# A change to a kernel

A Trainium2 kernel in raw Bass. Each change is traced through the code before it is run; then its result is given, and at the end why.

## The inputs

From the reference program:

~~~python
D_MODEL = 1024
BATCH = 1
SEQ = 512
DEPTH = 1
N_META = 16
EPS = 1e-6
D_FF = 2816
MLA_HEADS = 8
MLA_Q_RANK = 256
MLA_KV_RANK = 128
MLA_NOPE = 64
MLA_ROPE = 32
MLA_V = 64
ROPE_THETA = 10000.0
Q_BLOCK = 128
GDN_HEADS = 8
GDN_DK = 64
GDN_DV = 64
CONV_K = 4
CHUNK = 64
SPLITS = (MLA_Q_RANK, MLA_KV_RANK, MLA_ROPE,
          GDN_HEADS * GDN_DK, GDN_HEADS * GDN_DK, GDN_HEADS * GDN_DV,
          GDN_HEADS, GDN_HEADS, GDN_HEADS * GDN_DV,
          D_MODEL, D_MODEL)
D_IN = sum(SPLITS)
GDN_CONV_CH = 2 * GDN_HEADS * GDN_DK + GDN_HEADS * GDN_DV
HEAD_DIM = 64
D_MIX = D_MODEL
A_HEADS = D_MIX // 2 // HEAD_DIM
A_KV = A_HEADS // 4
B_HEADS = D_MIX // 2 // HEAD_DIM
B_KV = B_HEADS // 4
D_A = A_HEADS * HEAD_DIM
D_B = B_HEADS * HEAD_DIM
KV_A = A_KV * HEAD_DIM
KV_B = B_KV * HEAD_DIM
N_HEADS_TOTAL = A_HEADS + B_HEADS
SWA_WINDOW = 128
ATTN_BLOCK = 128
CMP_LEN = 32
CMP_STRIDE = 16
CMP_HIDDEN = 256
SEL_LEN = 64
SEL_TOPK = 16
NSA_WINDOW = 512
NSA_Q_CHUNK = 32
def setup_inputs(seed=0):
    out = dict(first_inputs(seed))
    for name, value in second_inputs(seed + 1).items():
        if name != "x":
            out[name + "_2"] = value
    return out
def setup_inputs(seed=0):
    import zlib
    import numpy as np
    out = dict(_drawn_inputs(seed))
    spreads = {}
    factors = {'ffn1_norm': 5.821,
     'mix_norm': 4.563,
     'q_norm': 8.0,
     'kv_norm': 8.0,
     'gdn_norm': 7.908,
     'ffn2_norm': 7.483,
     'final_norm': 2.902,
     'b_ada_2': 8.0,
     'norm_gain_2': 5.818,
     'b_nsa_gate_2': 8.0,
     'q_gain_a_2': 8.0,
     'k_gain_a_2': 8.0,
     'sinks_2': 49.783,
     'q_gain_b_2': 8.0,
     'k_gain_cmp_2': 8.0,
     'k_gain_sel_2': 8.0,
     'k_gain_win_2': 8.0,
     'cmp_pos_k_2': 8.0,
     'cmp_pos_v_2': 3.282,
     'w_cmp_k1_2': 5.766,
     'w_cmp_k2_2': 5.322,
     'rel_bias_2': 4.322}
    for name, (base, spread) in spreads.items():
        noise = np.random.default_rng([zlib.crc32(name.encode()), seed]).standard_normal(out[name].shape)
        drawn = base * np.exp(spread * noise) if base else spread * noise
        out[name] = __import__('jax').numpy.asarray(drawn.astype(out[name].dtype))
    for name, factor in factors.items():
        out[name] = (out[name] * factor).astype(out[name].dtype)
    return out
~~~

## The kernel

This version passes the check below. Parts that the changes do not touch are left out, as marked.

~~~python
import math
from contextlib import ExitStack
import numpy as np
import concourse.bass as bass
from concourse import mybir
P = 128
D_MODEL, SEQ, N_META, D_FF = 1024, 512, 16, 2816
EPS = 1e-6
KD = D_MODEL // P
T1 = N_META + SEQ
HT = T1 // 2
NH = 8
FJ = D_FF // P
FHALF = FJ // 2
PIECE = 4 * P
FP = 272
QT = SEQ // P
CH = 64
NCH = (T1 + 48) // CH
PAD = NCH * CH - T1
NU = 4 * NCH
# ... lines 22 to 25 left out
NCMP = 31
# ... lines 27 to 35 left out
START = {}
_n = 0
for _name, _c, _ in STREAM:
    START[_name] = _n
# ... lines 40 to 61 left out
def build(nc, io):
# ... lines 63 to 65 left out
    def sem(name):
        return ctx.enter_context(nc.semaphore(name))
# ... lines 68 to 70 left out
    def size(shape):
        n = 4
        for s in shape[1:]:
            n *= s
        return (n + 31) // 32 * 32
# ... lines 76 to 93 left out
    NSINK = place("NSINK", [P, NH])
    SNK = place("SNK", [P, 2 * NH])
    KEEP = place("KEEP", [P, T1])
    arena = top[0]
    SIZES = {}
    def region(start, *items):
        off, out = start, []
        for name, shape, dtype in items:
            out.append(at(name, shape, dtype, off))
            off += size(shape)
            assert off <= 229344, (name, off)
        return out + [off]
    U3 = [P, NU, CH]
    UH, UL, a_u = region(arena, ("UH", [P, KD, T1], f32r), ("UL", [P, KD, T1], f32r))
    UHS, ULS, a_v = region(arena, ("UHS", [P, KD, SEQ], f32r), ("ULS", [P, KD, SEQ], f32r))
    a_v += 1024
    RSTD, SQ, _ = region(a_u, ("RSTD", [P, T1], f32), ("SQ", [P, KD, T1], f32))
    FH, FL, SNAP, SX, TANH1, SILU1, GF1, GH, GL, _ = region(
        arena, ("FH", [P, 7, 4, FP], f32r), ("FL", [P, 7, 4, FP], f32r), ("SNAP", [P, 4, HT], f32),
# ... lines 113 to 121 stand in the diff
        ("ADA", [P, 2, D_MODEL], f32), ("SILUC", [P, D_MODEL], f32), ("JUNK", [P, D_MODEL], f32),
        ("SILUT", [P, D_MODEL], f32))
    GHS, GLS, _ = region(a_u + size([P, T1]) + size([P, 48]), ("GHS", [P, FHALF, SEQ], f32r), ("GLS", [P, FHALF, SEQ], f32r))
    REV = TAB[0:16, TABS["oh"]:TABS["oh"] + 383]
    NROW = NCH * CH
# ... lines 127 to 129 left out
    RQ, RK, _ = region(a_u + 8 * size([P, T1]) + size([P, 3, T1]), ("RQ", [P, T1], f32), ("RK", [P, T1], f32))
    ROT, a_rot = region(a_u + 4 * size([P, T1]), ("ROT", [P, 4, SEQ], f32))
    KROT = PR
    QH, KH, a_qk = region(arena, ("QH", [96, NH, SEQ], f32), ("KH", [96, NH, T1], f32))
# ... lines 134 to 139 left out
    CHM, _ = region(a_qk, ("CHM", [P, 2, P], f32r))
# ... lines 141 to 144 left out
    GSQ, _ = region(a_tr - size([P, 8, T1]), ("GSQ", [P, 8, T1], f32))
    TR, a_prc = region(a_tr, ("TR", [40, 4, NROW], f32))
    EU, _ = region(a_tr, ("EU", U3, f32))
    PRC, GPB, _ = region(a_prc, ("PRC", [P, 12, NROW], f32), ("GPB", [P, NU], f32))
# ... lines 149 to 155 left out
    VTANH, _ = region(arena + 2 * size(U3), ("VTANH", [P, 4, T1], f32))
# ... lines 157 to 160 left out
    VN, _ = region(a_qk + 3 * size(U3), ("VN", [P, 2, 4, CH], f32))
    UL2, UH2, _ = region(a_prc + 12 * size([P, NROW]) - 2 * size([P, KD, SEQ]), ("UL2", [P, KD, SEQ], f32r),
                         ("UH2", [P, KD, SEQ], f32r))
    GOH, GOL, OSQ, OR, ZT, _ = region(
# ... lines 165 to 172 left out
    W1K, _ = region(a_v + 13 * size([P, SEQ]), ("W1K", [P, 16, 256], f32))
    W1V, _ = region(a_oc - size([P, QT, SEQ]) - size([P, 16, 256]), ("W1V", [P, 16, 256], f32))
    XP, _ = region(a_oc - size([P, QT, SEQ]), ("XP", [P, 2, 16, 64], f32))
    HTN, HCT, _ = region(a_oc, ("HTN", [P, 256], f32), ("HCT", [P, 256], f32))
    CPT, _ = region(a_oc, ("CPT", [NCMP, 2, NH, P], f32))
# ... lines 178 to 181 left out
    KSQ, KRS, BONR, PSH, PSL, _ = region(a_psq, ("KSQ", [P, 32], f32), ("KRS", [P, 32], f32), ("BONR", [P, P], f32r),
                                         ("PSH", [P, 2, SEQ], f32r), ("PSL", [P, 2, SEQ], f32r))
    PSQ, PRS = (TAB[:, TABS[x]:TABS[x] + 2 * SEQ].rearrange("p (a b) -> p a b", a=2) for x in ("cos", "lvl"))
    CPB, _ = region(a_v, ("CPB", [P, 4 * NH, NCMP], f32))
    YH, YL, _ = region(arena, ("YH", [P, KD, SEQ], f32r), ("YL", [P, KD, SEQ], f32r))
    PB2, PTS2, NM2, RS2, RI2, NMF, YW, _ = region(
# ... lines 188 to 190 left out
    OB, YF, _ = region(a_v, ("OB", [P, SEQ], f32), ("YF", [P, SEQ], f32))
# ... lines 192 to 228 left out
    def load_h(eng, i):
        ks = slice(i * KD // 2, (i + 1) * KD // 2)
        eng.dma_start(H[:, ks, :], io["h"][ks].rearrange("k p t -> p k t")).then_inc(h_ld[i], 16)
# ... lines 232 to 238 left out
    mm_done, evac = sem("chunk_multiplied"), sem("chunk_evacuated")
# ... lines 240 to 275 left out
        "merge_gates_ready", "merged_ready", "merged_hi", "merged_lo"))
# ... lines 277 to 285 stand in the diff
    sink_s = sem("sink_shifted")
# ... lines 287 to 289 left out
        "q_rows_spread", "exponents_shifted"))
# ... lines 291 to 298 stand in the diff
    U0, I0, G0 = 4 * NH, 4 * QT, QT
# ... lines 300 to 311 left out
    def stream(eng, name, body, straight=False, first=0):
        n0, count = START[name], COUNT[name]
        at_ = ORDER.index(name)
        after = chunk_width(ORDER[at_ + 1], 0) if at_ + 1 < len(ORDER) else 0
        head = 2 if n0 == 0 else first
        def one(j):
            n = n0 + j
            body(n, j, n // 2, n % 2, chunk_width(name, (j + 1) % 2) if j + 1 < count else after)
        if straight:
            head = count
        for j in range(head):
            one(j)
        trips = (count - head - 1) // 2
        if trips > 1:
            with eng.Fori(0, trips) as i:
                for s in range(2):
                    n = n0 + head + s
                    body(2 * i + n, 2 * i + head + s, i + n // 2, n % 2,
                         chunk_width(name, (head + s + 1) % 2))
            done = head + 2 * trips
        else:
            done = head
        for j in range(done, count):
            one(j)
# ... lines 336 to 339 left out
    SQUARED = sum(1 + KD // wide for _, wide in SUMMED.values())
    def token_half(half):
        return slice(N_META + HS * half, N_META + HS * (half + 1))
    def last_down(f, half, j):
        return f == 1 and half == 1 and isinstance(j, int) and j == KD - 1
# ... lines 345 to 348 left out
    def parts(v):
# ... lines 350 to 361 stand in the diff
        return isinstance(n, int) and n in SEVEN
    def ends_run(n):
        return n + 1 not in SEVEN
    def piece_source(n, i):
        kind, at_ = PIECES[i]
        return RAW[:, n % 2, at_ * PIECE:(at_ + 1) * PIECE] if kind == "raw" else SX[:, :]
    def piece_place(t, n, i):
        where = RING[(7 * (n - SEVEN_FIRST[n]) + i) % 8]
        return t[:, where // 4, where % 4 * PIECE:(where % 4 + 1) * PIECE]
    def piece_free(eng, n, i):
        q = 7 * (n - SEVEN_FIRST[n]) + i
        if q < 8:
            eng.wait_ge(mm_done, SEVEN_FIRST[n] - (1 if q < 4 else 0))
        else:
            eng.wait_ge(p_mm, 7 * SEVEN[SEVEN_FIRST[n]] + q - 7)
    def place_free(eng, n):
        if isinstance(n, int) and n - 1 in SEVEN:
            eng.wait_ge(p_mm, 7 * SEVEN[n - 1] + 2)
        elif isinstance(n, int) and n - 2 in SEVEN:
            eng.wait_ge(p_mm, 7 * SEVEN[n - 2] + 7)
        elif not isinstance(n, int) or n >= 2:
            eng.wait_ge(mm_done, n - 1)
# ... lines 384 to 399 left out
    def head_pairs():
        out = []
        for qi in range(QT):
            for b, kind in enumerate(("A", "sel", "win")):
                for j in range(4):
                    first = max(qi - 1, 0) if kind == "A" else 0
# ... lines 406 to 435 left out
    def _(sp):
        sp.dma_start(COL[:, :], io["cols"]).then_inc(col_ld, 16)
        for i in range(2):
            sp.dma_start(first_half(RAW, i), io["f1u0"][0].rearrange("p (a b) -> p a b", a=2)[
                :, :, i * KD // 2 * P:(i + 1) * KD // 2 * P]).then_inc((w0_ld, raw_ld[0])[i], 16)
        load_h(sp, 1)
        sp.dma_start(TAB[:, 0:TABS["cos"]], io["tabs"][:, 0:TABS["cos"]]).then_inc(ones_ld, 16)
        def load(name):
            def body(n, j, turn, slot, nxt):
                if isinstance(n, int) and n == 0:
                    return
                if isinstance(n, int) and n - 2 in SEVEN:
                    sp.wait_ge(p_lo, 7 * SEVEN[n - 2] + 7)
                elif not isinstance(n, int) or n >= 2:
                    sp.wait_ge(lo_rdy, n)
                w = chunk_width(name, (n - START[name]) % 2 if isinstance(n, int) else
# ... lines 452 to 457 stand in the diff
            return body
        def spread_rows():
            sp.wait_ge(gt_d, 6)
            sp.dma_start(io["rows"][0], RW[B8, 0, :]).then_inc(row_st, 16)
            sp.dma_start(io["rows"][1], RW[A8, 1, :]).then_inc(row_st, 16)
            sp.wait_ge(row_st, 32)
            for i, (t, landed) in enumerate(((EU, kx_ld), (QX, qx_ld))):
                if i:
                    sp.wait_ge(kn_ps, 4)
                for p in range(2):
                    sp.dma_start(pair_rows(t)[CH * p:CH * (p + 1), :, :],
                                 bass.AP(io["rows"].tensor, (NH * i + p) * NROW, [[0, CH], [2 * NROW, 4], [1, NROW]]))\
# ... lines 470 to 479 left out
        for j in range(4):
            sp.wait_ge(evac, n0 + j + 1)
            sp.dma_start(io["out"][2 * j:2 * j + 2].rearrange("k p t -> p k t"),
                         H[:, 2 * j:2 * j + 2, N_META:T1]).then_inc(out_st, 16)
        sp.wait_ge(out_st, 64)
    @block.gpsimd
    def _(pool):
        G2, G1 = nc.gpsimd.tensor_tensor, nc.gpsimd.tensor_scalar
        def raw_piece(n, at_):
            return RAW[:, n % 2, at_ * PIECE:(at_ + 1) * PIECE]
# ... lines 490 to 508 stand in the diff
        G2(form(3), form(0), form(7), ALU.subtract).then_inc(fs_rdy, 1)
        pool.wait_ge(fd_rdy, 1)
        pool.wait_ge(fs_rdy, 1)
        lower_sums(SEVEN_RUNS[0][0])
        pool.wait_ge(fd_rdy, 2)
        G2(form(6), form(2), form(1), ALU.subtract).then_inc(fs_rdy, 1)
        for run in SEVEN_RUNS:
            for n in run:
                if SEVEN[n]:
                    lower_sums(n)
                whole_sums(n)
        pool.wait_ge(rev_rdy, 1)
        for x, n in enumerate(REV_AT):
            pool.wait_ge(evac, n)
            rows = slice(x * P // len(REV_AT), (x + 1) * P // len(REV_AT))
            pool.dma_start(io["rev"][:, rows, 0:383], REV.unsqueeze(1).to_broadcast([16, P // len(REV_AT), 383]))\
                .then_inc(rev_st, 16)
        pool.dma_start(io["rev0"].unsqueeze(1), REV[:, 0:1]).then_inc(rev_st, 16)
        pool.wait_ge(rot_rdy, 1)
        for h in (2, 6, 3, 7):
            rows = slice(32 * (h % 4), 32 * (h % 4) + 32)
            G2(QH[CH:96, h, :], ROT[rows, h // 4, :], ROT[rows, 2 + h // 4, :], ALU.add).then_inc(px_d, 1)
# ... lines 531 to 535 left out
        for b in range(NB):
            G2(units(EU, b), units(EU, b), decay(b), ALU.subtract).then_inc(px_d, 1)
# ... lines 538 to 541 left out
        for b in range(NB):
            G2(units(IX, b), units(QX, b), decay(b), ALU.subtract).then_inc(px_d, 1)
# ... lines 544 to 546 left out
        for b in range(NB):
            pool.wait_ge(px_d, 23 + b)
            G2(units(IX, b), units(IX, b), over(tab("mlater", 0, CH), UB), ALU.add).then_inc(px_d, 1)
        pool.wait_ge(cv_t, 12)
        for t in range(4):
            G2(VTANH[:, t, :], VTANH[:, t, :], PRC[:, 8 + t, PAD:], ALU.mult).then_inc(px_d, 1)
        for t in range(4):
            pool.wait_ge(px_d, 35 + t)
            G2(PRC[:, 8 + t, PAD:], PRC[:, 8 + t, PAD:], VTANH[:, t, :], ALU.add).then_inc(cv_s, 1)
        for x, k in enumerate((3, 4, 5, 6, 7, 0, 1, 2)):
# ... lines 557 to 566 left out
            G2(UL2[:, k, :], gained, UH2[:, k, :].bitcast(f32), ALU.subtract).then_inc(ul_rdy, 1)
        pool.wait_ge(evac, START["wo"] + 1)
        pool.dma_start(SILUC[:, :], io["c"].partition_broadcast(P)).then_inc(c_ld, 16)
        for s in range(2):
            pool.dma_start(ADA[:, s, :], io["ada"][s]).then_inc(ada_ld[s], 16)
        with pool.Fori(1, 12) as i:
            for s in range(2):
                pool.wait_ge(ada_used, 2 * i + s - 1)
                pool.dma_start(ADA[:, s, :], io["ada"][2 * i + s]).then_inc(ada_ld[s], 16)
        pool.wait_ge(ss_done, TURN[5])
        pool.dma_start(W1V[:, :, :], io["w1v"]).then_inc(w1_ld, 16)
        pool.dma_start(W1K[:, :, :], io["w1k"]).then_inc(w1_ld, 16)
        pool.dma_start(W2C[:, :, :, :], io["w2"]).then_inc(w1_ld, 16)
        pool.wait_ge(rev_st, 16 * len(REV_AT) + 16)
        pool.wait_ge(cmp_m, 1)
# ... lines 582 to 605 left out
    def _(pe):
        mm = nc.tensor.matmul
        def mm3(out, slot, c, hi, lo, first, last, w=P):
# ... lines 609 to 697 left out
        def ffn(f, c0, w):
            hi, lo = parts(3 * f)
            gh, gl = hidden(f)
            for half in range(2):
# ... lines 702 to 726 left out
                def down(n, j, turn, slot, nxt):
# ... lines 728 to 1133 left out
        def merge(n, j, turn, slot, nxt):
# ... lines 1135 to 1147 left out
            last.then_inc(mm_done, 1)
        stream(pe, "mg", merge)
        def outward(hi, lo):
            def body(n, j, turn, slot, nxt):
# ... lines 1152 to 1159 left out
                last.then_inc(mm_done, 1)
# ... lines 1161 to 1164 left out
        for half in range(2):
            for c in range(2):
# ... lines 1167 to 1183 left out
                        mm(PS[:, 3, 0:SEQ], ONES, GF[:, 0, 0:SEQ], start=True, stop=True).then_inc(ss_done, 1)
# ... lines 1185 to 1191 stand in the diff
                    last = mm(PS[CH * kv:CH * (kv + 1), 6, 0:256], XP[:, kv, lp, :], w1[:, lp, :], start=lp == 0,
# ... lines 1193 to 1204 stand in the diff
                       HC[:, m, g * 32:g * 32 + NCMP], start=m == 0, stop=m == 1)
                for m in range(2):
                    last = mm(PS[0:NCMP, 7, CH * g:CH * (g + 1)], HC[:, 2 + m, g * 32:g * 32 + NCMP],
# ... lines 1208 to 1218 stand in the diff
                c = NCMP * (4 * qi + h % 4)
                last = mm(PS[:, 6 + h // 4, c:c + NCMP], P2[rows, 2 + h % 4, P * qi:P * (qi + 1)],
                          KCF[rows, 0:NCMP], start=True, stop=True)
# ... lines 1222 to 1228 stand in the diff
                last = nc.tensor.transpose(PS[0:NCMP, 6 + h // 4, P * (h % 4):P * (h % 4 + 1)],
                                           CPB[:, 16 * (h // 4) + 4 * qi + h % 4, :], IDENT)
            last.then_inc(ct_ps, 1)
        def compressed_out(qi):
# ... lines 1233 to 1235 left out
            elif qi >= 2:
# ... lines 1237 to 1285 left out
        last.then_inc(mm_done, 1)
# ... lines 1287 to 1290 left out
        def last_product(n, j, turn, slot, nxt):
# ... lines 1292 to 1299 left out
            last.then_inc(mm_done, 1)
        stream(pe, "wo2", last_product)
    @block.scalar
    def _(act):
        A = nc.scalar.activation
        chain = Chain(act, act_chain)
        def hi_part(n, slot, turn, w):
            if seven(n):
                for i in range(4):
                    piece_high(n, i)
            elif w:
                act.wait_ge(raw_ld[slot], 16 * turn + 16)
# ... lines 1312 to 1319 stand in the diff
            A(piece_place(WHI, n, i), piece_source(n, i), ACT.Copy).then_inc(p_hi, 1)
        def form_high(i):
            if i in (3, 6):
                act.wait_ge(fs_rdy, 1 if i == 3 else 2)
            elif i in (2, 4):
                act.wait_ge(fd_rdy, 2 if i == 2 else 1)
            else:
                act.wait_ge(xn_rdy, 4 if i == 0 else KD)
            A(FH[:, i, :, 0:HT], XB[:, i, :, 0:HT], ACT.Copy, scale=-1.0 if i == 2 else 1.0).then_inc(f_hi, 1)
# ... lines 1329 to 1356 left out
        def copied(n, which, bank, product):
            c = SEVEN[n]
            act.wait_ge(p_mm, 7 * c + product + 1)
            A(SNAP[:, which, :], PS[:, 4 * (n % 2) + bank, 0:HT], ACT.Copy).then_inc(snap, 1)
# ... lines 1361 to 1363 left out
        def seven_up(n, j, q, nxt):
            c, first, last = SEVEN[n], n == SEVEN_FIRST[n], ends_run(n)
            if first:
                piece_high(n, 4)
            if c:
                act.wait_ge(comb, 2 * c - 1)
            copied(n, 0, 0, 0)
            if first:
                piece_high(n, 5)
                piece_high(n, 6)
            else:
                hidden_high(q - 1, j - 1)
            if not last:
                piece_high(n + 1, 0)
# ... lines 1378 to 1394 stand in the diff
            A(TANH1[:, q % 2, :], SILU1[:, q % 2, :], ACT.Tanh, scale=0.5).then_inc(tanh_rdy, 1)
            if last:
                hidden_high(q, j)
            else:
                piece_high(n + 1, 5)
                piece_high(n + 1, 6)
        def ffn(f, c0, w):
            TANH, SILU, GF = staging(f)
            for half in range(2):
                m0 = f * FJ + half * FHALF - START[f"f{f + 1}u{half}"]
                def up(n, j, turn, slot, nxt):
                    q = n + m0
# ... lines 1407 to 1423 stand in the diff
                        act.wait_ge(c_ld, 16)
                        A(SILUT[:, :], SILUC[:, :], ACT.Tanh, scale=0.5).then_inc(ct_rdy, 1)
                    act.wait_ge(gn_rdy, q + 1)
                    if not isinstance(q, int) or q >= 2:
                        act.wait_ge(silu_rdy, q - 1)
                    A(TANH[:, slot, 0:w], SILU[:, slot, 0:w], ACT.Tanh, scale=0.5).then_inc(tanh_rdy, 1)
                    act.wait_ge(gf_rdy, q + 1)
# ... lines 1431 to 1443 stand in the diff
        act.wait_ge(eps_rdy, 1)
# ... lines 1445 to 1729 left out
        def gate_tanh(c):
# ... lines 1731 to 1733 left out
            elif c > 7:
# ... lines 1735 to 1737 left out
        def value_places():
            act.wait_ge(evac, START["wi"] + 1)
            for g in range(2):
# ... lines 1741 to 1757 stand in the diff
            if qi >= 2:
# ... lines 1759 to 1805 left out
    def _(dve):
# ... lines 1807 to 1809 left out
        def lo_part(n, slot, w):
# ... lines 1811 to 1813 left out
            elif w:
                dve.wait_ge(hi_rdy, n + 2)
                place_free(dve, n)
                TT(WLO[:, slot, 0:w], RAW[:, slot, 0:w], WHI[:, slot, 0:w].bitcast(f32),
                   ALU.subtract).then_inc(lo_rdy, 1)
        def piece_low(n, i):
            dve.wait_ge(p_hi, 7 * SEVEN[n] + i + 1)
            piece_free(dve, n, i)
            TT(piece_place(WLO, n, i), piece_source(n, i), piece_place(WHI, n, i).bitcast(f32), ALU.subtract)\
                .then_inc(p_lo, 1)
        def next_lo(n, slot, nxt):
            lo_part(n + 1, 1 - slot, nxt)
        def normed_halves(k):
            out = XB[:, 0:8:7, k, 0:HT] if k < KD // 2 else XB[:, 1:6:4, k - KD // 2, 0:HT]
            STT(out, halves(H[:, k, :]), col("ffn1", k), halves(KEEP[:, :]), ALU.mult, ALU.mult).then_inc(xn_rdy, 1)
        def form(i):
            return XB[:, i, :, 0:HT]
        def form_differences(i):
            if i == 4:
                dve.wait_ge(xn_rdy, KD)
                TT(form(4), form(5), form(7), ALU.subtract).then_inc(fd_rdy, 1)
            else:
                dve.wait_ge(fd_rdy, 1)
                TT(form(2), form(4), form(0), ALU.add).then_inc(fd_rdy, 1)
        def form_low(i):
            dve.wait_ge(f_hi, FORM_HI.index(i) + 1)
            if i in (0, 1, 2):
                dve.wait_ge(fs_rdy, 2 if i else 1)
            out, hi = FL[:, i, :, 0:HT], FH[:, i, :, 0:HT].bitcast(f32)
            if i == 2:
                last = STT(out, form(i), -1.0, hi, ALU.mult, ALU.subtract)
            else:
                last = TT(out, form(i), hi, ALU.subtract)
            last.then_inc(f_lo, 1)
# ... lines 1848 to 1850 left out
        def seven_up(n, j, q, nxt):
            c, s, first, last = SEVEN[n], n % 2, n == SEVEN_FIRST[n], ends_run(n)
# ... lines 1853 to 1875 left out
            dve.wait_ge(p_mm, 7 * c + 6)
            TT(g[:, HT:T1], SNAP[:, 1, :], PS[:, 4 * s + 2, 0:HT], ALU.add).then_inc(gn_rdy, 1)
# ... lines 1878 to 1883 left out
            dve.wait_ge(p_mm, 7 * c + 7)
            STT(GF1[:, q % 2, 0:HT], PS[:, 4 * s, 0:HT], -1.0, g[:, 0:HT], ALU.mult, ALU.mult).then_inc(evac, 1)
            dve.wait_ge(comb, 2 * c + 2)
            STT(GF1[:, q % 2, HT:T1], SNAP[:, 3, :], -1.0, g[:, HT:T1], ALU.mult, ALU.mult).then_inc(gf_rdy, 1)
# ... lines 1888 to 1892 left out
        def low(v, k):
# ... lines 1894 to 1896 left out
            STT(lo[:, k, 0:w], H[:, k, c0:c0 + w], col(GAIN[v], k), hi[:, k, 0:w].bitcast(f32), ALU.mult,
                ALU.subtract).then_inc(ul_rdy, 1)
# ... lines 1899 to 1913 left out
        def half_update(half, n):
# ... lines 1915 to 1919 left out
            else:
                dve.wait_ge(mm_done, n + 1)
# ... lines 1922 to 1933 left out
        def ada(m, slot, turn):
            dve.wait_ge(ada_ld[slot], 16 * turn + 16)
            if not isinstance(m, int) or m >= 1:
                dve.wait_ge(ada_used, m)
# ... lines 1938 to 1951 stand in the diff
            if isinstance(q, int) and q == FJ + 1:
# ... lines 1953 to 1966 left out
        def ffn(f, c0, w):
            gh, gl = hidden(f)
            TANH, SILU, GF = staging(f)
            for half in range(2):
                n0 = START[f"f{f + 1}u{half}"]
                m0 = f * FJ + half * FHALF - n0
                def up(n, j, turn, slot, nxt):
                    q = n + m0
# ... lines 1975 to 1987 stand in the diff
                    if f == 1:
                        modulation(q, slot, turn, m0 - FJ)
                    dve.wait_ge(mm_done, n + 1)
                    dve.wait_ge(rstd_rdy, TURN[3 * f])
                    if not isinstance(q, int) or q >= 2:
# ... lines 1993 to 2000 stand in the diff
                    dve.wait_ge(silu_rdy, q + 1)
                    if not isinstance(q, int) or q >= 2:
                        dve.wait_ge(gl_rdy, q - 1)
                    TT(GF[:, slot, 0:w], SILU[:, slot, 0:w], psum(4 * slot + 2, w),
# ... lines 2005 to 2017 stand in the diff
                        if f == 1:
# ... lines 2019 to 2023 left out
                            V.memset(GF[:, 0, 0:SEQ], 0.0).then_inc(s4_rdy, 1)
                    if last_down(f, half, j):
                        half_update(0, n)
                        return
                    dve.wait_ge(mm_done, n + 1)
# ... lines 2029 to 2034 stand in the diff
                        if f == 0:
                            low(1, j)
                stream(dve, f"f{f + 1}u{half}", up, straight=f == 0, first=0 if half else 2)
# ... lines 2038 to 2044 stand in the diff
        V.memset(CST[:, 0:1], EPS).then_inc(eps_rdy, 1)
        V.memset(KEEP[:, 0:SEQ], 0.0).then_inc(eps_rdy, 1)
        dve.wait_ge(col_ld, 16)
        for i in range(2):
# ... lines 2049 to 2051 left out
            TT(first_half(WLO, i), first_half(RAW, i), first_half(WHI, i).bitcast(f32), ALU.subtract).then_inc(lo_rdy, 1)
# ... lines 2053 to 2060 left out
        def project(dst, w, per, v=None, inside=None):
            def body(n, j, turn, slot, nxt):
# ... lines 2063 to 2065 left out
                dve.wait_ge(mm_done, n + 1)
# ... lines 2067 to 2322 left out
        def pair_attention():
# ... lines 2324 to 2327 left out
            for i in range(n + 6):
                if i < n:
# ... lines 2330 to 2337 left out
                    for p in range(2):
                        for e, y in enumerate(x["pairs"]):
# ... lines 2340 to 2342 left out
                            first = NSINK[:, h:h + 1] if x["kind"] == "A" else NMF[:, p, fars - 1:fars] if w > near else 3.0e38
# ... lines 2344 to 2526 left out
        def outward(n, j, turn, slot, nxt):
            next_lo(n, slot, nxt)
            dve.wait_ge(mm_done, n + 1)
# ... lines 2530 to 2544 left out
        def shifted_low(half, k):
            a = HS * half
            dve.wait_ge(uh_rdy, KD * (ROUND[5] + half) + k + 1)
            STT(ULS[:, k, a:a + HS], SQ[:, k, token_half(half)], MOD[:, k:k + 1], UHS[:, k, a:a + HS].bitcast(f32),
                ALU.add, ALU.subtract).then_inc(ul_rdy, 1)
# ... lines 2550 to 2566 left out
        def head_lows(c):
# ... lines 2568 to 2571 left out
            TT(PSL[:, 0:w, :], PSQ[:, 0:w, :], PSH[:, 0:w, :].bitcast(f32), ALU.subtract).then_inc(n_sq, 1)
# ... lines 2573 to 2583 left out
        def key_places():
            dve.wait_ge(evac, START["wi"] + 1)
            for g in range(2):
# ... lines 2587 to 2606 stand in the diff
            V.tensor_copy(HC[:, :, :].rearrange("p (a m) n -> p a m n", a=2),
                          PS[:, 6, 0:256].rearrange("p (m a n) -> p a m n", m=2, a=2))\
                .then_inc(cmp_v, 1)
        def compressed_read():
            dve.wait_ge(cmp_m, 3)
# ... lines 2612 to 2619 stand in the diff
            m = tab(name, 0, QT * NCMP).rearrange("p (q n) -> p q n", q=QT)
# ... lines 2621 to 2625 left out
        def compressed_shift():
            dve.wait_ge(cmp_m, 5)
# ... lines 2628 to 2630 left out
            chain(last)
# ... lines 2632 to 2643 stand in the diff
            for g in range(2):
# ... lines 2645 to 2649 left out
            TT(CPB[:, :, :], CPB[:, :, :], heads(M8[:, 3, :]), ALU.mult).then_inc(cmp_v, 1)
        def bias_tiles():
            dve.wait_ge(dt_ld, 32)
            for h in range(NH):
                TT(DT[:, h, :], DT[:, h, :], tab("mA", 0, 256), ALU.add)
                last = STT(DT[:, 8 + h, :], DT[:, 8 + h, :], B31[:, 8 + h:9 + h], tab("mB", 0, 256),
                           ALU.subtract, ALU.add)
# ... lines 2657 to 2697 left out
        dve.wait_ge(mm_done, n + 2)
# ... lines 2699 to 2706 left out
        dve.wait_ge(mm_done, n + 1)
# ... lines 2708 to 2786 left out
        for half in range(2):
# ... lines 2788 to 2846 left out
def program(nc, shapes):
    io = {n: nc.dram_tensor("in_" + n, s, mybir.dt.float32, kind="ExternalInput").ap()
          for n, s in shapes.items()}
    io["rev"] = nc.dram_tensor("rev", [16, P, 384], mybir.dt.float32).ap()
    io["rows"] = nc.dram_tensor("rows", [2, NH, NCH * CH], mybir.dt.float32).ap()
    io["rev0"] = nc.dram_tensor("rev0", [16], mybir.dt.float32).ap()
    io["out"] = nc.dram_tensor("out", [KD, P, SEQ], mybir.dt.float32, kind="ExternalOutput").ap()
# ... lines 2854 to 2863 left out
~~~

## The check

Each version is built for the chip and then run in the instruction-level simulator with its race detector on. The run must end, and the outputs must be finite and agree with the reference within bounds. A version can fail by a data race, a semaphore race, a deadlock, NaN or inf, wrong values, a read of memory that it has not written, or a refusal by the build. The simulator fills memory that was never written with NaN and refuses most reads of bytes that still belong to an earlier tile.

## Change 1, to the kernel above

~~~diff
--- before.py
+++ after.py
@@ -113,9 +113,7 @@
         ("SX", [P, PIECE], f32), ("TANH1", [P, 2, T1], f32), ("SILU1", [P, 2, T1], f32), ("GF1", [P, 2, T1], f32),
         ("GH", [P, FHALF, T1], f32r), ("GL", [P, FHALF, T1], f32r))
     XB, _ = region(arena + size([P, 7, 4, FP]), ("XB", [P, 8, 4, FP], f32))
-    a_gh = arena + 2 * size([P, 7, 4, FP]) + size([P, 4, HT]) + size([P, PIECE]) + 3 * size([P, 2, T1])
-    UH0, _ = region(a_gh + size([P, 3, T1]), ("UH0", [P, KD, T1], f32r))
-    UL0, _ = region(a_gh + size([P, FHALF, T1]) + size([P, 3, T1]), ("UL0", [P, KD, T1], f32r))
+    UH0, UL0, _ = region(arena, ("UH0", [P, KD, T1], f32r), ("UL0", [P, KD, T1], f32r))
     _, _, _, TANH, SILU, GF, ADA, SILUC, JUNK, SILUT, _ = region(
         a_u, ("RSTD_", [P, T1], f32), ("GPAD", [P, 48], f32), ("ROOM", [P, 2 * FJ // 2, T1], f32),
         ("TANH", [P, 2, T1], f32), ("SILU", [P, 2, T1], f32), ("GF", [P, 2, T1], f32),
@@ -277,9 +275,8 @@
     s4_rdy = sem("plain_squares_accumulated")
     n_sq, n_ss, n_r, n_n = sem("qk_squared"), sem("qk_summed"), sem("qk_rstd"), sem("qk_normed")
     z_t, z_s, bg_d, bg_a = sem("z2_tanh"), sem("z2_silu"), sem("branch_gate_sum"), sem("branch_gate_tanh")
-    w1_ld, xc_rdy, xv_rdy, xp_rdy, cmp_m, cmp_a, cmp_v = (sem(x) for x in (
-        "compress_weights_loaded", "compress_k_input", "compress_v_input", "compress_blocks",
-        "compress_products", "compress_scalar_steps", "compress_vector_steps"))
+    w1_ld, cmp_m, cmp_a, cmp_v = (sem(x) for x in (
+        "compress_weights_loaded", "compress_products", "compress_scalar_steps", "compress_vector_steps"))
     ct_ps, ct_ev, co_ps, co_rdy = (sem(x) for x in (
         "cmp_probs_t", "cmp_probs_t_ready", "cmp_o_psum", "cmp_o_ready"))
     out_st = sem("out_stored")
@@ -291,8 +288,10 @@
     pc_rdy1, ri_rdy, den_ps, den_rdy, ob_rdy, far_rdy = (sem(x) for x in (
         "pair_probs_copied_1", "factors_ready", "factors_t_psum", "factors_t_ready", "branch_sum_ready",
         "far_min_ready"))
-    sum_rdy, p_hi, p_lo, p_mm, snap, comb = (sem(x) for x in (
-        "weight_sums_ready", "piece_hi_ready", "piece_lo_ready", "product_multiplied", "product_copied",
+    sx_ld, f4_ld, f5_ld, f6_ld, f7_ld = (sem(x) for x in (
+        "lower_copy_loaded", "lower_sum_added", "left_sum_added", "three_added", "four_added"))
+    p_hi, p_lo, p_mm, snap, comb = (sem(x) for x in (
+        "piece_hi_ready", "piece_lo_ready", "product_multiplied", "product_copied",
         "products_combined"))
     xn_rdy, fd_rdy, fs_rdy, f_hi, f_lo = (sem(x) for x in (
         "normed_halves_ready", "form_differences_ready", "form_sums_ready", "form_hi_ready", "form_lo_ready"))
@@ -350,12 +349,11 @@
         return (UH0, UL0) if v == 0 else (UH2, UL2) if v == 2 else (UHS, ULS) if v >= 3 else (UH, UL)
     def staging(f):
         return (TANH, SILU, GF) if f else (TANH1, SILU1, GF1)
-    SEVEN_RUNS = (range(3, FHALF), range(START["f1u1"], START["f1u1"] + FHALF))
+    SEVEN_RUNS = (range(START["f1u1"], START["f1u1"] + FHALF),)
     SEVEN = {n: c for c, n in enumerate(n for run in SEVEN_RUNS for n in run)}
     SEVEN_FIRST = {n: run[0] for run in SEVEN_RUNS for n in run}
     RING = (4, 5, 6, 7, 3, 0, 1, 2)
     PIECES = (("raw", 0), ("raw", 1), ("raw", 0), ("sum", 0), ("raw", 2), ("raw", 1), ("raw", 3))
-    PIECE_SUM = {2: 3, 3: 1, 4: 2, 5: 4}
     PRODUCTS = ((0, True, 0), (1, True, 0), (0, False, 1), (2, True, 0), (0, False, 2), (2, False, 3), (0, False, 4))
     FORM_HI = (0, 1, 5, 2, 3, 4, 6)
     def seven(n):
@@ -452,6 +450,15 @@
                                 (slot - START[name]) % 2)
                 src = io[name][j] if name != "mg" else io["mg"][j, :, 0:w]
                 sp.dma_start(RAW[:, slot, 0:w], src).then_inc(raw_ld[slot], 16)
+                if seven(n):
+                    c = SEVEN[n]
+                    if c:
+                        sp.wait_ge(f6_ld, 16 * c)
+                        sp.wait_ge(p_lo, 7 * (c - 1) + 4)
+                    else:
+                        sp.wait_ge(fs_rdy, 1)
+                        sp.wait_ge(fd_rdy, 1)
+                    sp.dma_start(SX[:, :], io[name][j, :, 2 * PIECE:3 * PIECE]).then_inc(sx_ld, 16)
                 if isinstance(n, int) and n == 1:
                     sp.dma_start(RELB[:, :], io["rel"]).then_inc(tab_ld, 16)
                     sp.dma_start(TAB[:, TABS["cos"]:], io["tabs"][:, TABS["cos"]:]).then_inc(tab_ld, 16)
@@ -490,19 +497,18 @@
         def lower_sums(n):
             c = SEVEN[n]
             pool.wait_ge(raw_ld[n % 2], 16 * (n // 2) + 16)
-            if c:
-                pool.wait_ge(p_lo, 7 * (c - 1) + 4)
-            G2(SX[:, :], raw_piece(n, 2), raw_piece(n, 3), ALU.add).then_inc(sum_rdy, 1)
-            pool.wait_ge(sum_rdy, 4 * c + 1)
-            G2(raw_piece(n, 2), raw_piece(n, 0), raw_piece(n, 2), ALU.add).then_inc(sum_rdy, 1)
+            pool.wait_ge(sx_ld, 16 * c + 16)
+            pool.dma_start(SX[:, :], raw_piece(n, 3), accum_op=ALU.add).then_inc(f4_ld, 16)
+            pool.dma_start(raw_piece(n, 2), raw_piece(n, 0), accum_op=ALU.add).then_inc(f5_ld, 16)
         def whole_sums(n):
             c = SEVEN[n]
-            pool.wait_ge(sum_rdy, 4 * c + 2)
+            pool.wait_ge(f4_ld, 16 * c + 16)
+            pool.wait_ge(f5_ld, 16 * c + 16)
             pool.wait_ge(p_lo, 7 * c + 1)
-            G2(raw_piece(n, 0), SX[:, :], raw_piece(n, 0), ALU.add).then_inc(sum_rdy, 1)
-            pool.wait_ge(sum_rdy, 4 * c + 3)
+            pool.dma_start(raw_piece(n, 0), SX[:, :], accum_op=ALU.add).then_inc(f6_ld, 16)
+            pool.wait_ge(f6_ld, 16 * c + 16)
             pool.wait_ge(p_lo, 7 * c + 2)
-            G2(raw_piece(n, 1), raw_piece(n, 0), raw_piece(n, 1), ALU.add).then_inc(sum_rdy, 1)
+            pool.dma_start(raw_piece(n, 1), raw_piece(n, 0), accum_op=ALU.add).then_inc(f7_ld, 16)
         def form(i):
             return XB[:, i, :, 0:HT]
         pool.wait_ge(xn_rdy, KD)
@@ -1185,7 +1191,7 @@
                 if half:
                     last.then_inc(mm_done, 1)
         def compress_hidden():
-            pe.wait_ge(xp_rdy, 2)
+            pe.wait_ge(cmp_v, 3)
             pe.wait_ge(w1_ld, 48)
             for lp in range(16):
                 for kv, w1 in enumerate((W1K, W1V)):
@@ -1193,12 +1199,12 @@
                               stop=lp == 15)
             last.then_inc(cmp_m, 1)
         def compress_transposed():
-            pe.wait_ge(cmp_v, 1)
+            pe.wait_ge(cmp_v, 4)
             for m in range(2):
                 last = nc.tensor.transpose(PS[:, 6, P * m:P * (m + 1)], HCT[:, P * m:P * (m + 1)], IDENT)
             last.then_inc(cmp_m, 1)
         def compressed():
-            pe.wait_ge(cmp_v, 2)
+            pe.wait_ge(cmp_v, 5)
             for g in range(2):
                 for m in range(2):
                     mm(PS[CH * g:CH * (g + 1), 6, 0:NCMP], W2C[:, 0, m, :],
@@ -1208,11 +1214,11 @@
                               W2C[:, 1, m, :], start=m == 0, stop=m == 1)
             last.then_inc(cmp_m, 1)
         def compressed_sums():
-            pe.wait_ge(cmp_a, 2)
+            pe.wait_ge(cmp_a, 3)
             mm(PS[:, 6, 0:NCMP], BONES, KSQ[:, 0:NCMP], start=True, stop=True).then_inc(cmp_m, 1)
         def compressed_scores(qi):
             if qi == 0:
-                pe.wait_ge(cmp_v, 4)
+                pe.wait_ge(cmp_v, 7)
                 pe.wait_ge(n_n, 2)
             for h in range(NH):
                 rows = slice(CH * (h // 4), CH * (h // 4) + CH)
@@ -1222,7 +1228,7 @@
             if qi == QT - 1:
                 last.then_inc(cmp_m, 1)
         def compressed_transposed(qi):
-            pe.wait_ge(cmp_v, 7)
+            pe.wait_ge(cmp_v, 10)
             if qi:
                 pe.wait_ge(ct_ev, qi)
             for h in range(NH):
@@ -1312,8 +1318,8 @@
                 place_free(act, n)
                 A(WHI[:, slot, 0:w], RAW[:, slot, 0:w], ACT.Copy).then_inc(hi_rdy, 1)
         def piece_high(n, i):
-            if i in PIECE_SUM:
-                act.wait_ge(sum_rdy, 4 * SEVEN[n] + PIECE_SUM[i])
+            if i in (2, 3, 4, 5):
+                act.wait_ge({2: f6_ld, 3: f4_ld, 4: f5_ld, 5: f7_ld}[i], 16 * SEVEN[n] + 16)
             else:
                 act.wait_ge(raw_ld[n % 2], 16 * (n // 2) + 16)
             piece_free(act, n, i)
@@ -1378,17 +1384,16 @@
                 piece_high(n + 1, 1)
             act.wait_ge(gn_rdy, q)
             copied(n, 1, 0, 2)
-            if not last:
-                piece_high(n + 1, 2)
             act.wait_ge(gf_rdy, q)
             copied(n, 2, 2, 3)
             if last:
                 act.sem_inc(hi_rdy, n + 1 - SEVEN_FIRST[n])
                 hi_part(n + 1, (n + 1) % 2, (n + 1) // 2, nxt)
             else:
-                piece_high(n + 1, 3)
+                piece_high(n + 1, 2)
             copied(n, 3, 0, 4)
             if not last:
+                piece_high(n + 1, 3)
                 piece_high(n + 1, 4)
             act.wait_ge(gn_rdy, q + 1)
             act.wait_ge(silu_rdy, q - 1)
@@ -1407,17 +1412,10 @@
                     if seven(n):
                         seven_up(n, j, q, nxt)
                         return
-                    if isinstance(n, int) and n == 2:
-                        for i, k in enumerate((2, 3, 4, 6)):
-                            piece_high(3, i)
-                            form_high(k)
-                    elif not isinstance(n, int) or n >= 2:
+                    if not isinstance(n, int) or n >= 2:
                         next_hi(n, turn, slot, nxt)
                     elif n == 0:
                         hi_part(2, 0, 1, SLOT)
-                    else:
-                        for i in FORM_HI[:3]:
-                            form_high(i)
                     if isinstance(n, int) and n == START[f"f{f + 1}u0"]:
                         row_factors(3 * f)
                     if isinstance(n, int) and n == START["f2u0"]:
@@ -1431,13 +1429,16 @@
                     A(hidden(f)[0][:, j, 0:w], GF[:, slot, 0:w], ACT.Copy).then_inc(gh_rdy, 1)
                 def down(n, j, turn, slot, nxt):
                     next_hi(n, turn, slot, nxt)
+                    if f == 0 and half == 0:
+                        for i in {2: FORM_HI[:3], 3: FORM_HI[3:5], 4: FORM_HI[5:]}.get(j, ()):
+                            form_high(i)
                     if half == 1 and j == 0:
                         logs_and_exps()
                     if f == 0 and half == 1:
                         act.wait_ge(evac, n + 1)
                         high(1, j)
                 stream(act, f"f{f + 1}u{half}", up, straight=f == 0, first=2)
-                stream(act, f"f{f + 1}d{half}", down, straight=half == 1, first=0 if f else 2)
+                stream(act, f"f{f + 1}d{half}", down, straight=f == 0 or half == 1)
         def only_weights(n, j, turn, slot, nxt):
             next_hi(n, turn, slot, nxt)
         load_h(act, 0)
@@ -1741,17 +1742,17 @@
                 rows = slice(CH * g, CH * (g + 1))
                 A(XC[0:CH, 1, g, :], P2[rows, 1, :], ACT.Copy)
                 last = A(XC[CH:P, 1, g, 0:SEQ - 1], P2[rows, 1, 1:SEQ], ACT.Copy)
-            last.then_inc(xv_rdy, 1)
+            last.then_inc(cmp_a, 1)
         def compress_tanh():
             act.wait_ge(cmp_m, 1)
             A(HTN[:, :], PS[:, 6, 0:256], ACT.Tanh, scale=0.5).then_inc(cmp_a, 1)
         def compressed_factors():
-            act.wait_ge(cmp_v, 3)
+            act.wait_ge(cmp_v, 6)
             A(KSQ[:, 0:NCMP], KCF[:, 0:NCMP], ACT.Square).then_inc(cmp_a, 1)
             act.wait_ge(cmp_m, 4)
             rstd(KRS[:, 0:NCMP], PS[:, 6, 0:NCMP], CH).then_inc(cmp_a, 1)
         def compressed_exp():
-            act.wait_ge(cmp_v, 5)
+            act.wait_ge(cmp_v, 8)
             A(CPB[:, :, :], CPB[:, :, :], ACT.Exp).then_inc(cmp_a, 1)
         def compressed_probs(qi):
             act.wait_ge(ct_ps, qi + 1)
@@ -1938,14 +1939,18 @@
             STT(JUNK[:, :], ADA[:, slot, :], 0.5, SILUC[:, :], ALU.mult, ALU.mult,
                 accum_out=MOD[:, bass.ds(m, 1)] if not isinstance(m, int) else MOD[:, m:m + 1])\
                 .then_inc(ada_used, 1)
-        def while_first(n, step):
-            if n == 0:
-                for k in ((0,), (1,), range(2, KD))[step]:
+        def forms(j):
+            if j == 0:
+                dve.wait_ge(mm_done, FHALF)
+            if j < 2:
+                for k in range(4 * j, 4 * j + 4):
                     normed_halves(k)
-            elif n == 1 and step < 2:
-                form_differences((4, 2)[step])
-            elif n == 2 and step < 2:
-                form_low(5 + step)
+            elif j == 2:
+                form_differences(4)
+                form_differences(2)
+            else:
+                for i in range(2 * j - 6, min(2 * j - 4, 7)):
+                    form_low(i)
         def modulation(q, slot, turn, m0):
             if isinstance(q, int) and q == FJ:
                 return
@@ -1975,13 +1980,7 @@
                     if seven(n):
                         seven_up(n, j, q, nxt)
                         return
-                    opening = isinstance(n, int) and n <= 2
-                    if opening and n == 2:
-                        for i in range(5):
-                            form_low(i)
-                            if i < 4:
-                                piece_low(3, i)
-                    elif not isinstance(n, int) or n >= 2:
+                    if not isinstance(n, int) or n >= 2:
                         next_lo(n, slot, nxt)
                     elif n == 0:
                         lo_part(2, 0, SLOT)
@@ -1993,8 +1992,6 @@
                         dve.wait_ge(gf_rdy, q - 1)
                     RSTD = factors(3 * f)
                     TT(SILU[:, slot, 0:w], psum(4 * slot, w), RSTD[:, c0:c0 + w], ALU.mult).then_inc(gn_rdy, 1)
-                    if opening:
-                        while_first(n, 0)
                     dve.wait_ge(tanh_rdy, q + 1)
                     STT(SILU[:, slot, 0:w], TANH[:, slot, 0:w], 1.0, SILU[:, slot, 0:w], ALU.add, ALU.mult)\
                         .then_inc(silu_rdy, 1)
@@ -2005,13 +2002,9 @@
                        ALU.mult).then_inc(evac, 1)
                     dve.wait_ge(evac, n + 1)
                     TT(GF[:, slot, 0:w], GF[:, slot, 0:w], RSTD[:, c0:c0 + w], ALU.mult).then_inc(gf_rdy, 1)
-                    if opening:
-                        while_first(n, 1)
                     dve.wait_ge(gh_rdy, q + 1)
                     TT(gl[:, j, 0:w], GF[:, slot, 0:w], gh[:, j, 0:w].bitcast(f32),
                        ALU.subtract).then_inc(gl_rdy, 1)
-                    if opening:
-                        while_first(n, 2)
                 def down(n, j, turn, slot, nxt):
                     next_lo(n, slot, nxt)
                     if half == 1 and j == 0:
@@ -2029,6 +2022,8 @@
                     h = H[:, j, c0:c0 + w]
                     STT(h, psum(4 * slot, w), 0.25, h, ALU.mult, ALU.add)\
                         .then_inc(evac, 1)
+                    if f == 0 and half == 0 and j < 7:
+                        forms(j)
                     if half == 1:
                         dve.wait_ge(evac, n + 1)
                         add_squares((1, 4)[f], j, h, SILU[:, 0, 0:w], RSTD[:, c0:c0 + w])
@@ -2038,7 +2033,7 @@
                 if f == 0 and half == 0:
                     dve.wait_ge(rev_ps, 1)
                     TS(REV, PS[0:16, 6, 0:383], -1.0, None, ALU.mult).then_inc(rev_rdy, 1)
-                stream(dve, f"f{f + 1}d{half}", down, straight=half == 1, first=0 if f else 2)
+                stream(dve, f"f{f + 1}d{half}", down, straight=f == 0 or half == 1)
         V.memset(CST[:, 1:2], EPS * EPS)
         V.memset(CST[:, 4:5], 256 * EPS)
         V.memset(CST[:, 5:6], 4 * EPS)
@@ -2587,20 +2582,20 @@
                 rows = slice(CH * g, CH * (g + 1))
                 V.tensor_copy(XC[0:CH, 0, g, :], P2[rows, 0, :])
                 last = V.tensor_copy(XC[CH:P, 0, g, 0:SEQ - 1], P2[rows, 0, 1:SEQ])
-            last.then_inc(xc_rdy, 1)
+            last.then_inc(cmp_v, 1)
         def blocks(kv):
             V.memset(XP[:, kv, :, :].rearrange("p l (g n) -> p l g n", g=2)[:, :, :, NCMP:], 0.0)
-            dve.wait_ge((xc_rdy, xv_rdy)[kv], 1)
+            dve.wait_ge((cmp_v, cmp_a)[kv], 1)
             pos = col(("posk", "posv")[kv], 0, 16).unsqueeze(2).to_broadcast([P, 16, NCMP])
             for g in range(2):
                 x = XC[:, kv, g, :].rearrange("p (m l t) -> p t l m", l=8, t=2)[:, 0, :, :]
                 for far in range(2):
                     last = TT(XP[:, kv, 8 * far:8 * far + 8, 32 * g:32 * g + NCMP],
                               x[:, :, far:far + NCMP], pos[:, 8 * far:8 * far + 8, :], ALU.add)
-            last.then_inc(xp_rdy, 1)
+            last.then_inc(cmp_v, 1)
         def compress_silu():
             dve.wait_ge(cmp_m, 1)
-            dve.wait_ge(cmp_a, 1)
+            dve.wait_ge(cmp_a, 2)
             STT(HCT[:, :], HTN[:, :], 1.0, PS[:, 6, 0:256], ALU.add, ALU.mult).then_inc(cmp_v, 1)
         def compress_copied():
             dve.wait_ge(cmp_m, 2)
@@ -2612,8 +2607,8 @@
             TS(KCF[:, 0:NCMP], PS[:, 6, 0:NCMP], 0.5, None, ALU.mult).then_inc(cmp_v, 1)
             chain(TS(VCF[:, :, :], PS[0:NCMP, 7, 0:P].rearrange("p (g d) -> p g d", g=2), 0.5, None, ALU.mult))
         def compressed_keys():
-            dve.wait_ge(cmp_a, 3)
-            dve.wait_ge(cmp_v, 3)
+            dve.wait_ge(cmp_a, 4)
+            dve.wait_ge(cmp_v, 6)
             STT(KCF[:, 0:NCMP], KCF[:, 0:NCMP], col("kc"), KRS[:, 0:NCMP], ALU.mult, ALU.mult)\
                 .then_inc(cmp_v, 1)
         def masks(name):
@@ -2632,12 +2627,12 @@
             chain(V.tensor_reduce(M8[:, 0, :], CPB[:, :, :], AX.X, ALU.max))
             TT(CPB[:, :, :], CPB[:, :, :], heads(M8[:, 0, :]), ALU.subtract).then_inc(cmp_v, 1)
         def compressed_softmax():
-            dve.wait_ge(cmp_a, 4)
+            dve.wait_ge(cmp_a, 5)
             for g in range(2):
                 last = TT(tiles(CPB[:, 16 * g:16 * g + 16, :]), tiles(CPB[:, 16 * g:16 * g + 16, :]),
                           masks("c01"), ALU.mult)
             last.then_inc(cmp_v, 1)
-            dve.wait_ge(cmp_v, 6)
+            dve.wait_ge(cmp_v, 9)
             chain(V.tensor_reduce(M8[:, 1, :], CPB[:, :, :], AX.X, ALU.add))
             chain(TS(M8[:, 1, :], M8[:, 1, :], 1e-30, None, ALU.max))
             chain(V.reciprocal(M8[:, 2, :], M8[:, 1, :]))
~~~

### Trace

1. The hunks, in order.
 - Layout: `UH0, UL0` move to `arena`, over `FH`, `FL`, `XB`.
 - Semaphores: `xc_rdy, xv_rdy, xp_rdy` fold into `cmp_v`/`cmp_a`; `sum_rdy` becomes `sx_ld, f4_ld..f7_ld`.
 - `SEVEN_RUNS` loses `range(3, FHALF)`; only the f1u1 run stays. `PIECE_SUM` goes.
 - SP: loads `SX` for each seven chunk.
 - Pool: the four sums become accumulating DMAs on `SX` and `RAW`.
 - PE: compression waits renumbered.
 - ACT: `piece_high` waits, the piece order in `seven_up`, `form_high` moved from f1u0 into f1d0, f1d0 straight, compression counts.
 - DVE: `while_first` becomes `forms(j)` in f1d0, f1d0 straight, compression counts.

2. Space and aliasing. `UH0` is 8·528·4 = 16896 bytes, so the pair covers arena+0..33792. `FH` is 7·4·272·4 = 30464 bytes; `XB` and `FL` start at 30464. Does a form overwrite `UH0`/`UL0` while f1u0 multiplies? `forms(0)` begins with `dve.wait_ge(mm_done, FHALF)`, which is all 11 f1u0 chunks. `form_high` waits `xn_rdy` ≥ 4, which lies after that wait. Closed.

3. `XB` is 8·4·272·4 = 34816 bytes and ends at 65280. `SX` starts at 60928 + 4224 = 65152. Form 7's last row ends at 60928 + 3·1088 + 1056 = 65248, so the first `SX` load lands on 96 bytes of form 7. Its readers are `form(3)` on Pool (`fs_rdy` 1) and `form(4)` on DVE (`fd_rdy` 1). SP waits for both at c = 0, so that overlap is ordered.

4. Accumulating DMAs. The Trainium skill's DMA page says that accumulation is for GpSimd-issued DMAs, and that nothing holds the destination between read and write, so earlier accesses must be waited for by semaphore. f4 (`SX` += raw 3) waits `sx_ld` and `raw_ld`. f5 (raw 2 += raw 0) waits `raw_ld`. f6 (raw 0 += `SX`) waits f4, f5 and `p_lo` 7c+1. f7 waits f6 and `p_lo` 7c+2. The next `SX` load waits f6 and `p_lo` 7(c-1)+4. The sums equal the old ones. Ordered.

5. Chunk numbers. f1u0 has 11 chunks, n = 0..10. f1d0 has KD = 8, n = 11..18. f1u1 therefore starts at 19, and `SEVEN_RUNS[0][0]` is now 19 where it was 3.

6. Pool's order around the forms, unchanged by the diff: `G2(form(3), form(0), form(7), ...)` raises `fs_rdy` to 1, then `pool.wait_ge(fd_rdy, 1)`, `pool.wait_ge(fs_rdy, 1)`, `lower_sums(SEVEN_RUNS[0][0])`, `pool.wait_ge(fd_rdy, 2)`, and only then `G2(form(6), ...)` raises `fs_rdy` to 2. Question: does anything needed for chunk 19 stand behind `fs_rdy` 2?

7. `lower_sums(19)` waits `raw_ld[1]` ≥ 16·9+16 = 160. The odd chunks 1, 3, ..., 19 are ten loads of 16, so 160 needs chunk 19's own load. It also waits `sx_ld` ≥ 16, issued after that load. SP's body for n = 19 takes `sp.wait_ge(lo_rdy, n)` (17 is not in `SEVEN`), so `lo_rdy` ≥ 19.

8. Value of `lo_rdy`. Chunk 0's two halves add 2, and each later chunk adds one; this agrees with `hi_rdy, n + 2`. After chunk n it stands at n+2, so 19 means that chunk 17's low part is done. DVE makes it by `next_lo` in the body of n = 16, down j = 5.

9. DVE in f1d0 by hand.
 - n = 11, j = 0: lo of chunk 12, then `normed_halves` 0..3.
 - n = 12, j = 1: lo of 13, then 4..7; `xn_rdy` = 8.
 - n = 13, j = 2: lo of 14, then `form_differences(4)` and `(2)`; `fd_rdy` = 2.
 - n = 14, j = 3: lo of 15, `lo_rdy` = 17, then `form_low(0)` and `form_low(1)`.
 `form_low(1)` runs `dve.wait_ge(fs_rdy, 2 if i else 1)`, that is `fs_rdy` ≥ 2.

10. The circle. DVE at n = 14 waits `fs_rdy` 2. Pool raises it only past `lower_sums(19)`, which waits for chunk 19's load. SP issues that load at `lo_rdy` 19. `lo_rdy` stands at 17, and its next increments come from DVE in n = 15 and n = 16, behind the blocked `form_low(1)`. An offset of one in the count would not help: 17 is two short. Could another instruction raise `fs_rdy`? The printed lines show only the two G2 increments. ACT sticks too: at j = 4 (n = 15) `form_high(6)` waits `fs_rdy` 2, ahead of the hi of chunk 17, which `next_hi` makes in n = 16. In the version before the change the first chunk was 3, whose load needs only `lo_rdy` 3, so the same Pool order was harmless.

11. Values of the forms. In `down`, `STT(h, psum(4 * slot, w), 0.25, h, ...)` updates `H[:, j]` before `forms(j)` runs. `forms(0)` then normalises k = 0 from an `H[:, 0]` that already holds the first half's output. That would give wrong values in the second half, but only after the point where the engines have stopped.

12. Compression renumbering. `cmp_v` now counts XC 1, blocks 2 and 3, silu 4, copied 5, keys 6, normalised 7, shift 8, mask 9, last 10. The waits 3, 4, 5, 6, 7, 8, 9, 10 agree. `cmp_a` is shifted by one, with its waits. The order in which the two block calls run is on lines left out; this point is far past step 10.

13. Forecast: the cycle DVE `form_low(1)` → Pool `lower_sums(19)` → SP load 19 → DVE low part of chunk 17 exists on every schedule and is met midway through f1d0, before any result could be compared. The stale-`H` fault of step 11 ranks behind it. A deadlock is expected.

Verdict before the run: it deadlocks (chance of passing: 3 in 100).

### Result

The version failed with a data race.

~~~text
RaceCondition: Single-core race (core 0)
READ(H_49) without proper synchronization with prior op WRITE(H_49) which is DVE instruction #87, but this READ is only synchronized with DVE instructions through #84.
Prior Instruction I-13360 : DVE TensorScalarPtr wait:S[chunk_multiplied]>=12 out=[dt.float32@H_49_set:[[4224, 128], [1, 528]]] in=[dt.float32@PS_set+2296:[[4096, 128], [1, 528]], 0.25, dt.float32@H_49_set:[[4224, 128], [1, 528]]] op0=AluOpType.mult reverse0=False op1=AluOpType.add reverse1=False apply_transpose=False is_tensor_scalar_addr=False is_scalar_tensor_tensor=True is_tensor_tensor_scan=False negate_second_output=False  update:S[chunk_evacuated]++1
Current Instruction I-13362 : DVE TensorScalarPtr wait:S[chunk_multiplied]>=11 out=[dt.float32@XB_78_set:[[8704, 128], [7616, 2], [1, 264]]] in=[dt.float32@H_49_set:[[4224, 128], [1, 528]], dt.float32@COL_54_set:[[188, 128], [1, 1]], dt.float32@KEEP_62_set:[[528, 128], [1, 528]]] op0=AluOpType.mult reverse0=False op1=AluOpType.mult reverse1=False apply_transpose=False is_tensor_scalar_addr=False is_scalar_tensor_tensor=True is_tensor_tensor_scan=False negate_second_output=False  update:S[normed_halves_ready]++1
Prior Instruction Traceback:
  File
~~~

## Trying a fix

The prior write, I-13360, is the `STT` into `H[:, 0]` at n = 11: its wait is 12 and it raises `evac`. The reader, I-13362, is `normed_halves(0)`, whose wait for 11 is `FHALF`. The change put `forms(j)` behind that update, and no wait on DVE's own write stands between. An `evac` wait would leave step 11's wrong values, so `forms(j)` has to precede the update. With it there, `forms(0)` and `forms(1)` read all eight rows before any of them changes, and each update then waits `xn_rdy` for its row. Likewise `form_low(0)` overwrites the bytes of `form(0)`, which `form_differences(2)` reads; a `fd_rdy` wait closes that. Step 10's cycle stands too, so `form(6)` must precede `lower_sums(19)`. The traceback is cut.

~~~diff
--- before.py
+++ after.py
@@ -516,7 +516,7 @@
         pool.wait_ge(fd_rdy, 1)
         pool.wait_ge(fs_rdy, 1)
-        lower_sums(SEVEN_RUNS[0][0])
         pool.wait_ge(fd_rdy, 2)
         G2(form(6), form(2), form(1), ALU.subtract).then_inc(fs_rdy, 1)
+        lower_sums(SEVEN_RUNS[0][0])
         for run in SEVEN_RUNS:
             for n in run:
@@ -1949,4 +1949,5 @@
                 form_differences(4)
                 form_differences(2)
+                dve.wait_ge(fd_rdy, 2)
             else:
                 for i in range(2 * j - 6, min(2 * j - 4, 7)):
@@ -2020,9 +2021,11 @@
                         return
                     dve.wait_ge(mm_done, n + 1)
+                    if f == 0 and half == 0:
+                        if j < 7:
+                            forms(j)
+                        dve.wait_ge(xn_rdy, j + 1)
                     h = H[:, j, c0:c0 + w]
                     STT(h, psum(4 * slot, w), 0.25, h, ALU.mult, ALU.add)\
                         .then_inc(evac, 1)
-                    if f == 0 and half == 0 and j < 7:
-                        forms(j)
                     if half == 1:
                         dve.wait_ge(evac, n + 1)
~~~

Rows 0 to 3 are read at j = 0 and rows 4 to 7 at j = 1, each before its update, so order and values both hold. `fs_rdy` 2 now needs only `fd_rdy` 2, which frees `form_low(1)`. Each `form_low` needs ACT steps of an earlier chunk, so the later `evac` closes no new circle. The counts and the space are unchanged. The main risk is a further fault in the left-out lines of PE or of `seven_up` on DVE. Chance of passing: 66 in 100.

The patched version passed the check.

The pass bears out both reorderings together, without testing any hunk alone; it was not run on a chip. The patch cures the fault and keeps the change, but now `evac` follows each step of `forms`. No run shows the added `xn_rdy` and `fd_rdy` waits to be needed. The cause's "before any of them changes" is false: `H[:, 0]` changes at j = 0, before `forms(1)`. "Needs only" omits Pool's waits for `xn_rdy` and `fs_rdy` 1.

## Why change 1 failed

The Trainium skill's VectorE page states the rule: the DRAIN that follows every DVE op by itself does not make a same-engine read-after-write safe. Before the change `while_first(0, ...)` normalised during f1u0, before any down product touched `H`, so no such read existed.

A chip would be harmed: even with perfect ordering the value read is the wrong one, as the code shows (not run).

The deadlock has its own rule: an engine must not wait for a load that depends on work behind its own next signal.

The trace in hindsight. Step 11 had the two instructions but went wrong: it took the STT's result as settled before `normed_halves(0)` reads it, asked only about values, and placed the fault "only after the point where the engines have stopped". Step 9 itself puts `normed_halves` 0..3 at n = 11 and step 10 blocks DVE at n = 14, so the read comes three chunks earlier. No step asked which wait joins the STT to the read, while the nearby `add_squares` path takes `dve.wait_ge(evac, n + 1)` first. Step 2 quoted `dve.wait_ge(mm_done, FHALF)` for the aliasing and stopped there. Step 13 therefore ranked a later failure first.

The cycle of steps 7 to 10 recounts correctly (`lo_rdy` 17 against 19), and the patched version reorders exactly those Pool lines, but no run shows the hang.

To carry over. When a block of VectorE reads moves behind a VectorE write of the same buffer, look for a wait that can pass only after that write has completed, on its own semaphore or on a signal that follows it, and check whether the old or the new value was meant; then date each fault by its chunk before ranking it.
